# A change to a kernel

A Trainium2 kernel in Tile. Each change is traced through the code before it is run; then its result is given, and at the end why.

## The inputs

From the reference program:

~~~python
D_MODEL = 1024
BATCH = 1
SEQ = 256
DEPTH = 2
CTX_LEN = 256
GRID_W = 64
N_MIXERS = 2
FFN_DIM = 2816
N_FOURIER_GROUPS = 4
FOURIER_GROUP_DIM = D_MODEL // N_FOURIER_GROUPS
RET_HEADS = 4
RET_QK_DIM = D_MODEL // RET_HEADS
RET_V_DIM = 2 * D_MODEL // RET_HEADS
RET_QK_TOTAL = RET_HEADS * RET_QK_DIM
RET_V_TOTAL = RET_HEADS * RET_V_DIM
RET_IN_DIM = 2 * RET_QK_TOTAL + 2 * RET_V_TOTAL
RET_CHUNK = 128
ROPE_BASE = 10000.0
N_MOD = 9
NORM_EPS = 1e-6
N_FOURIER_LAYERS = (DEPTH + N_MIXERS - 1) // N_MIXERS
N_RET_LAYERS = DEPTH // N_MIXERS
D_FF = 2816
HG_DK = 128
HG_HEADS = D_MODEL // HG_DK
HG_DV = D_MODEL // HG_HEADS
HG_WK = HG_HEADS * HG_DK
HG_WV = HG_HEADS * HG_DV
HG_CHUNK = 64
ATT_PATTERNS = ((128, 1), (512, 4), (2048, 16))
ATT_GROUPS = 3
ATT_HEADS = 4
ATT_DH = 128
ATT_W = ATT_GROUPS * ATT_HEADS * ATT_DH
ATT_OUT = ATT_HEADS * ATT_DH
ROPE_THETA = 10000.0
EPS = 1e-6
P_IN = sum(SPLIT_SIZES)
_drawn_inputs = setup_inputs
def setup_inputs(seed=0):
    out = dict(first_inputs(seed))
    for name, value in second_inputs(seed + 1).items():
        if name != "x":
            out[name + "_2"] = value
    return out
def setup_inputs(seed=0):
    import zlib
    import numpy as np
    out = dict(_drawn_inputs(seed))
    spreads = {}
    factors = {'ada_b': 2.926,
     'norm_g': 4.055,
     'four_b': 8.0,
     'hgrn_lb_logits_2': 3.436,
     'attn_q_norm_2': 8.0,
     'attn_k_norm_2': 8.0}
    for name, (base, spread) in spreads.items():
        noise = np.random.default_rng([zlib.crc32(name.encode()), seed]).standard_normal(out[name].shape)
        drawn = base * np.exp(spread * noise) if base else spread * noise
        out[name] = __import__('jax').numpy.asarray(drawn.astype(out[name].dtype))
    for name, factor in factors.items():
        out[name] = (out[name] * factor).astype(out[name].dtype)
    return out
~~~

## The kernel

This version passes the check below. Parts that the changes do not touch are left out, as marked.

~~~python
import numpy as np
from collections import deque
from contextlib import ExitStack
import concourse.bass as bass
import concourse.tile as tile
from concourse import mybir
from concourse._compat import with_exitstack
F32 = mybir.dt.float32
F32R = mybir.dt.float32r
I32 = mybir.dt.int32
U8 = mybir.dt.uint8
AF = mybir.ActivationFunctionType
OP = mybir.AluOpType
# ... lines 14 to 16 left out
KT = 8
N1 = 512
N2 = 256
# ... lines 20 to 22 left out
NRAW = 4
NSLOT = 44
# ... lines 25 to 34 left out
def const_tables():
# ... lines 36 to 59 left out
    ss = np.concatenate([-s, s], axis=1).astype(f)
    t["arope"] = np.stack([cc, ss], axis=0).reshape(2, 2, 128, 128).transpose(2, 0, 1, 3).copy()
# ... lines 62 to 70 left out
    for h in (1, 2, 4, 8, 16):
        hm.append((p // (2 * h) == q // (2 * h)) & (p % (2 * h) < h) & (q % (2 * h) >= h))
    t["hmask"] = np.stack(hm).transpose(1, 0, 2).astype(f)
    return t
class Ker:
    def __init__(self, tc, I, out, plan):
        self.tc, self.nc, self.I, self.out = tc, tc.nc, I, out
        self.V, self.A, self.T = self.nc.vector, self.nc.scalar, self.nc.tensor
        self.free = deque(range(NSLOT))
        self.where = {}
# ... lines 81 to 101 stand in the diff
        self.stp = ctx.enter_context(tc.tile_pool(name="stp", bufs=2))
        self.psp = ctx.enter_context(tc.tile_pool(name="psp", bufs=NMM, space=PSUM))
        self.pax = ctx.enter_context(tc.tile_pool(name="pax", bufs=8 - NMM, space=PSUM))
    def alloc(self, shape, dt=F32):
        i = self.free.popleft()
        self.uid += 1
        t = self.ar.tile(shape, dt, name=f"s{i}_{self.uid}", tag=f"s{i}")
        self.where[id(t)] = (i, t)
        self.peak = max(self.peak, NSLOT - len(self.free))
        return t
    def rel(self, *ts):
        for t in ts:
            i, _ = self.where.pop(id(t))
            self.free.append(i)
    def tmp(self, shape, dt=F32):
        return self.tmpp.tile(shape, dt, name="tmp", tag="tmp")
    def mm(self, shape=(128, 512)):
        return self.psp.tile(list(shape), F32, name="mm", tag="mm")
    def aux(self, shape=(128, 512)):
# ... lines 121 to 127 stand in the diff
        self.rawt[i] = (t, v, n)
    def _split(self, i):
        src, raw = self.plan[i]
        if raw:
            return
        t, v, n = self.rawt.pop(i)
# ... lines 134 to 148 stand in the diff
                if self.wsplit >= (self.wget if self.hold is None else self.hold) + 3:
                    break
                self._split(self.nspl)
                self.wsplit += 1
            self.nspl += 1
    def resume(self):
        self.splim = None
        if self.plan is not None:
            self.flush()
            self.pump()
    def get(self, src, raw=False):
        self.asked.append((src, raw))
        i = self.nget
        self.nget += 1
        if self.plan is None:
            return (self.nc, self.nc) if not raw else self.nc
# ... lines 165 to 179 stand in the diff
                f()
        elif self.bg:
            if not self.quiet:
# ... lines 183 to 188 stand in the diff
        self.quiet = False
    def defer(self, fn):
        self.pend.append(fn)
    def flush(self):
        while self.pend:
            self.pend.popleft()()
    def mm3(self, ps, ah, al, bh, bl, first, last):
        T = self.T
        T.matmul(ps, ah, bh, start=first, stop=False)
        T.matmul(ps, ah, bl, start=False, stop=False)
        T.matmul(ps, al, bh, start=False, stop=last)
    def split_to(self, h, l, src):
        self.A.activation(h, src, AF.Copy)
        self.V.tensor_sub(l, src, h.bitcast(F32))
    def rsqrt(self, ms, n):
        V = self.V
        t = self.tmpp.tile([128, 3, n], F32, name="nw", tag="nw", bufs=3)
        h, y, a = t[:, 0], t[:, 1], t[:, 2]
        V.tensor_scalar(h, ms, EPS, -0.5, OP.add, OP.mult)
        V.tensor_scalar(y.bitcast(I32), h.bitcast(I32), -0.5, float(0x5f3759df - 2 ** 30 - 2 ** 22), OP.mult,
                        OP.add)
        for _ in range(3):
            V.tensor_mul(a, y, y)
            V.tensor_mul(a, a, h)
            V.scalar_tensor_tensor(y, a, 1.5, y, OP.add, OP.mult)
        return y
class Split:
    def __init__(self, K, nt, n):
        self.K, self.n, self.per = K, n, 512 // n
        self.hs, self.ls = [], []
        self.grow(nt)
    def grow(self, nt):
        K, n = self.K, self.n
        cnt = -(-nt // self.per)
        self.hs += [K.alloc([128, self.per, n], F32R) for _ in range(cnt)]
        self.ls += [K.alloc([128, self.per, n], F32R) for _ in range(cnt)]
    def h(self, k, a=0, b=None):
        return self.hs[k // self.per][:, k % self.per, a:b or self.n]
    def l(self, k, a=0, b=None):
        return self.ls[k // self.per][:, k % self.per, a:b or self.n]
    def rel(self):
        self.K.rel(*[t for t in self.hs + self.ls if t is not None])
    def rel_k(self, k):
        self.K.rel(self.hs[k], self.ls[k])
        self.hs[k] = self.ls[k] = None
class Many:
    def __init__(self, K, nt, n, dt=F32):
        self.K, self.n, self.per = K, n, 512 // n
        cnt = -(-nt // self.per)
        self.ts = [K.alloc([128, self.per, n], dt) for _ in range(cnt)]
    def __call__(self, k, a=0, b=None):
        return self.ts[k // self.per][:, k % self.per, a:b or self.n]
    def rel(self):
        self.K.rel(*self.ts)
# ... lines 243 to 252 left out
class Model(Ker):
    def consts(self):
        nc, V = self.nc, self.V
# ... lines 256 to 268 left out
        self.rb = self.cst.tile([128, N2], F32, name="rb")
# ... lines 270 to 280 left out
    def ada_first(self, ch):
        V, A, T = self.V, self.A, self.T
        w = self.I["ada_n"].rearrange("(k p) m -> p k m", p=128)
        pa = self.aux([128, 256])
        for k in range(0, KT, 2):
            r = self.get(w[:, k:k + 2, ch * D:(ch + 1) * D], raw=True)
# ... lines 287 to 292 left out
        A.activation(sb, pa, AF.Copy)
# ... lines 294 to 298 left out
        for s in range(2):
            src = pt.rearrange("p i (j q) -> p i j q", j=4)[:, :, :, s]
            V.tensor_tensor(m[:, :, :, s], src, bias, OP.add)
        self.ada_use(0, ch)
    def ada_use(self, l, ch):
        V = self.V
        g = ch // 3
        if ch % 3 == 1:
            ng = self.v("norm_g", 24 * l + 8 * g)
            for s in range(2):
                V.scalar_tensor_tensor(self.ca[:, 8 * g:8 * g + 8, s], self.mod[:, 8 * ch:8 * ch + 8, s],
                                       1.0, ng, OP.add, OP.mult)
# ... lines 311 to 313 left out
    def ada_begin(self):
        self.cb = []
        for n in ("c", "c_ctx"):
            t = [self.alloc([128, 512]) for _ in range(2)]
            src = self.I[n + "_row"]
            for i in range(2):
                self.nc.scalar.dma_start(t[i], bass.AP(tensor=src.tensor, offset=src.offset + 512 * i,
                                                       ap=[[0, 128], [1, 512]])
                                         if self.plan is not None else None)
            self.cb.append(t)
        self.bg.append(lambda: [self.A.activation(t, t, AF.Silu) for tt in self.cb for t in tt])
    def ada_steps(self, l, ch):
        V = self.V
        ns = 2 if (l == 0 or ch < 5) else 1
        st = {}
        def part(q, j):
            def f():
                if j == 0:
                    row = 9216 * l + 1024 * ch + 256 * q
                    src = self.I["ada_t"][row:row + 256].rearrange("(j p) k -> p j k", p=128)
                    st["r"] = self.get(src, raw=True)
                    if q == 0:
                        st["a"] = self.stp.tile([128, 8, 2, 2], F32, name="ada", tag="ada", bufs=2)
                r, a = st["r"], st["a"]
                for s in range(ns):
                    for i in range(2):
                        jk = self.tmpp.tile([128, 512], mybir.dt.bfloat16, name="jb", tag="jb", bufs=1)
                        V.scalar_tensor_tensor(jk, r[:, j, 512 * i:512 * i + 512], 1.0, self.cb[s][i],
                                               OP.mult, OP.mult, accum_out=a[:, 2 * q + j, s, i:i + 1])
                if q == 3 and j == 1:
                    for s in range(ns):
                        m = self.mod[:, 8 * ch:8 * ch + 8, s]
                        V.tensor_add(m, a[:, :, s, 0], a[:, :, s, 1])
                        V.tensor_add(m, m, self.v("ada_b", 72 * l + 8 * ch))
                    self.ada_use(l, ch)
            return f
        return [f for q in range(4) for f in (part(q, 0), part(q, 1)) + ((None,) if q % 2 else ())]
    def stat(self, d, c, sqs=None, scale=None, keep=False):
# ... lines 352 to 357 left out
        if scale is None:
            self.A.activation(q, src, AF.Square)
        else:
            self.A.activation(q, src, AF.Square, scale=scale)
# ... lines 362 to 378 left out
    def norm_steps(self, g, s, H, wait=0, gap=2, per=2, xa=None):
        V, A = self.V, self.A
# ... lines 381 to 384 left out
        def tiles(d0, d1):
            def f():
                if d0 == 0:
                    st["pb"] = self.aux([128, 256])
                    self.bcast(st["pb"], st["r"], 256)
                for d in range(d0, d1):
                    sc, b = self.ca[:, 8 * g + d, s:s + 1], self.mod[:, 24 * g + d, s:s + 1]
                    h, l = H.h(d, c.start, c.stop), H.l(d, c.start, c.stop)
                    if xa:
                        t = xa(d)
                        V.tensor_mul(t, t, st["pb"])
                        A.activation(h, t, AF.Identity, bias=b)
                        self.flush()
                        self.defer(lambda t=t, h=h, l=l, b=b: V.scalar_tensor_tensor(
                            l, t, b, h.bitcast(F32), OP.add, OP.subtract))
                        continue
                    t = self.tmp([128, 256])
                    V.tensor_mul(t, self.x[:, d, c], st["pb"])
                    A.activation(h, t, AF.Identity, scale=sc, bias=b)
                    f = self.tmp([128, 256])
                    V.tensor_scalar(f, t, sc, b, OP.mult, OP.add)
                    self.flush()
                    self.defer(lambda f=f, h=h, l=l: V.tensor_sub(l, f, h.bitcast(F32)))
                if d1 == KT:
                    self.flush()
                    if xa:
                        xa.rel()
            return f
        return [None] * wait + [one] + [None] * (gap - 1) + [tiles(d, d + per) for d in range(0, KT, per)]
    def gemm_t(self, ps, u, X, m, c, k0, k1, first, last, j0=0):
        wh, wl = u
        for k in range(k0, k1):
            e = slice(128 * m, 128 * m + 128)
            self.mm3(ps, wh[:, k - k0, e], wl[:, k - k0, e], X.h(k - j0, c.start, c.stop),
                     X.l(k - j0, c.start, c.stop), first and k == k0, last and k == k1 - 1)
    def gemm_n(self, ps, u, X, tt, k0=0, k1=KT):
        wh, wl = u
        for k in range(k0, k1):
            c0 = 128 * tt
            self.mm3(ps, X.h(k, c0, c0 + 128), X.l(k, c0, c0 + 128), wh[:, k - k0], wl[:, k - k0],
                     k == k0, k == k1 - 1)
    def ffn2s(self, H, wg, wu, wd, gate, g_next, mid=None, late=(1, 1, 4)):
        both = slice(0, N1)
        Gs = {}
        def up(f0, f1):
            G = Gs[f0] = Split(self, f1 - f0, N1)
            for f in range(f0, f1, 2):
                ug = self.getw(wg, 0, KT, 128 * f, 128 * f + 256)
                pg = [self.mm() for _ in range(2)]
                if f == 0:
                    self.hold = self.wget
                    uu = self.getw(wu, 0, KT, 128 * f, 128 * f + 256)
                    pu = [self.mm() for _ in range(2)]
                    for c in STREAM:
                        for u, p in ((ug, pg), (uu, pu)):
                            for m in range(2):
                                self.gemm_t(p[m][:, c], u, H, m, c, 0, KT, True, True)
                                self.tick()
                        self.drain_urgent()
                    self.hold = None
                    for m in range(2):
                        self.ffn_act(G, m, pg[m], pu[m], N1)
                    continue
                for m in range(2):
                    self.gemm_t(pg[m], ug, H, m, both, 0, KT, True, True)
                    self.tick()
                uu = self.getw(wu, 0, KT, 128 * f, 128 * f + 256)
                for m in range(2):
                    pu = self.mm()
                    self.gemm_t(pu, uu, H, m, both, 0, KT, True, True)
                    self.ffn_act(G, f - f0 + m, pg[m], pu, N1)
                    self.tick()
            self.flush()
        def down(f0, f1):
            G = Gs[f0]
            ks = ((f0, f0 + 5), (f0 + 5, f1)) if f1 - f0 > 8 else ((f0, f1),)
            for mp in range(4):
                pd = [self.mm() for _ in range(2)]
                for k0, k1 in ks:
                    u = self.getw(wd, k0, k1, 256 * mp, 256 * mp + 256)
                    for m in range(2):
                        self.gemm_t(pd[m], u, G, m, both, k0, k1, k0 == f0, k1 == f1, f0)
                        if k1 == f1:
                            self.resid(2 * mp + m, pd[m], gate, both)
                        self.tick()
            G.rel()
# ... lines 471 to 474 left out
        H.rel()
# ... lines 476 to 478 left out
        H = self.by_stream(Gs[18], 18, wd, gate, g_next, None, late)
        Gs[18].rel()
        return H
    def resid(self, d, ps, gate, c):
        for s in range(2):
            e = slice(max(c.start, STREAM[s].start), min(c.stop, STREAM[s].stop))
            if e.start < e.stop:
                self.V.scalar_tensor_tensor(self.x[:, d, e], ps[:, e.start - c.start:e.stop - c.start],
                                            gate(d, s), self.x[:, d, e], OP.mult, OP.add)
    def by_stream(self, G, f0, w, gate, g_next, evac=None, late=(1, 1, 4)):
        us = [self.getw(w, f0, f0 + 4, 0, 512)]
        self.hold = self.wget
        us.append(self.getw(w, f0, f0 + 4, 512, 1024))
        H = None
        self.quiet = True
        for s, c in enumerate(STREAM):
            xa = Many(self, KT, N2)
            for d in range(KT):
                ps = self.mm([128, 256])
                self.gemm_t(ps, us[d // 4], G, d % 4, c, f0, f0 + 4, True, True, f0)
                (evac or (lambda d, ps, c: self.resid(d, ps, gate, c)))(d, ps, c)
                self.stat(d, c)
                self.A.activation(xa(d), self.x[:, d, c], AF.Copy, scale=self.ca[:, 8 * g_next + d, s:s + 1])
                self.tick()
                if s == 1 and d == 3:
                    self.hold = None
            if s == 0:
                H = Split(self, KT, N1)
                self.urgent.extend(self.norm_steps(g_next, 0, H, 2, 2, xa=xa))
        self.drain_urgent()
        self.quiet = True
        self.urgent.extend(self.norm_steps(g_next, 1, H, *late, xa=xa))
        return H
    HALVES = ((0, 12), (12, 22))
    def ffn(self, X, wg, wu, wd, resid, after=None, shift=False):
        n = N2 + 2 if shift else N2
        cx, c = slice(0, n), slice(0, N2)
        for hi, (f0, f1) in enumerate(self.HALVES):
            G = Split(self, f1 - f0, N2)
# ... lines 518 to 550 left out
    def ffn_act(self, G, f, pg, pu, n, rb=None, shift=False):
        V, A = self.V, self.A
        sg = self.tmp([128, n])
# ... lines 554 to 590 left out
    def fourier(self, H, g_next):
        V, A, T = self.V, self.A, self.T
        th, tl, sh, sl = self.dft
        Ys = [Split(self, 0, N2) for _ in range(2)]
        steps = [(g, s) for s in range(2) for g in range(4)]
# ... lines 596 to 625 left out
        for i, (g, s) in enumerate(steps):
# ... lines 627 to 630 left out
            if i:
                two(*steps[i - 1])
        two(*steps[-1])
# ... lines 634 to 636 left out
        gate = lambda d, s: self.mod[:, 40 + d, s:s + 1]
        for i in range(2):
            u = self.getw(w, 0, 4, 512 * i, 512 * i + 512)
            for m in range(4):
# ... lines 641 to 643 left out
                self.resid(4 * i + m, ps, gate, slice(0, N1))
                self.tick()
        def evac(d, ps, c):
            s = c.start // 256
            t = self.tmp([128, 256])
            V.tensor_scalar(t, ps, self.v("four_b", d, 1), gate(d, s), OP.add, OP.mult)
# ... lines 650 to 653 left out
        H = self.by_stream(Shift, 4, w, None, g_next, evac)
        for Y in Ys:
            Y.rel()
        return H
    def ret_prep(self):
        nc, V = self.nc, self.V
        self.rr = [self.alloc([128, 2, 256]) for _ in range(2)]
# ... lines 661 to 666 left out
        nc.scalar.dma_start(t[:, 0], bass.AP(tensor=src.tensor, offset=src.offset, ap=[[0, 128], [1, 8]])
                            if self.plan is not None else None)
# ... lines 669 to 673 left out
    def ret_mask(self, hd):
        V, A = self.V, self.A
# ... lines 676 to 687 left out
        A.activation(mc, self.dist, AF.Exp, bias=nd256[:, f], scale=nd[:, f])
        t2 = self.tmp([128, 2, 256])
        A.activation(t2, self.dist, AF.Exp, bias=nd256[:, b], scale=pd[:, b])
# ... lines 691 to 693 left out
        V = self.V
# ... lines 695 to 701 left out
    def retention(self, H, before, after):
        V, A, T = self.V, self.A, self.T
        wi, wo = self.I["ret_w_in"][0], self.I["ret_w_out"][0]
        gate = lambda d, s: self.mod[:, 40 + d, s:s + 1]
        def out_proj(hd, O, last):
            for mp in range(2):
                u = self.getw(wo, 4 * hd, 4 * hd + 4, 512 * mp, 512 * mp + 512)
                for m in range(4):
                    ps = self.mm([128, 256])
                    self.gemm_t(ps, u, O, m, LAT, 0, 4, True, True)
                    self.resid(4 * mp + m, ps, gate, LAT)
                    if last:
                        after(4 * mp + m)
                    self.tick()
# ... lines 716 to 718 left out
        for hd in range(4):
            uq = self.getw(wi, 0, KT, 256 * hd, 256 * hd + 256)
            pq = [self.mm([128, 256]) for _ in range(2)]
            for m in range(2):
                self.gemm_t(pq[m], uq, H, m, LAT, 0, KT, True, True)
                self.tick()
# ... lines 725 to 729 left out
            yr, sg = [], []
            for q in range(2):
                c = 4096 + 512 * hd + 256 * q
                ug = self.getw(wi, 0, KT, c, c + 256)
                sg.append(self.alloc([128, 2, 256]))
                for m in range(2):
                    ps = self.mm([128, 256])
                    self.gemm_t(ps, ug, H, m, LAT, 0, KT, True, True)
                    A.activation(sg[q][:, m], ps, AF.Silu)
                    self.tick()
            self.drain_urgent()
            uk = self.getw(wi, 0, KT, 1024 + 256 * hd, 1280 + 256 * hd)
            pk = [self.mm() for _ in range(2)]
            for m in range(2):
                self.gemm_t(pk[m], uk, H, m, slice(0, N1), 0, KT, True, True)
                self.tick()
# ... lines 746 to 748 left out
            for m in range(2):
                A.activation(c32[:, m], pk[m][:, 256:], AF.Copy, scale=1.0 / 16)
            kh = [self.alloc([128, 2, 256], F32R) for _ in range(2)]
            kl = [self.alloc([128, 2, 256], F32R) for _ in range(2)]
# ... lines 753 to 755 left out
            def v_unit(q):
                c = 2048 + 512 * hd + 256 * q
                uv = self.getw(wi, 0, KT, c, c + 256)
                vh = [self.alloc([128, 2, 256], F32R) for _ in range(2)]
                vl = [self.alloc([128, 2, 256], F32R) for _ in range(2)]
                for tt in range(4):
                    ps = self.mm([128, 256])
                    self.gemm_n(ps, uv, H, tt)
                    self.split_to(vh[tt // 2][:, tt % 2], vl[tt // 2][:, tt % 2], ps)
                    self.tick()
                return vh, vl
            def y_unit(v):
                vh, vl = v
                y = self.alloc([128, 2, 256])
                for e in range(2):
# ... lines 771 to 776 left out
                    A.activation(y[:, e], ps, AF.Copy)
                yr.append(y)
                self.rel(*vh, *vl)
            v0 = v_unit(0)
            Ph = [self.alloc([128, 2, 256], F32R) for _ in range(2)]
            Pl = [self.alloc([128, 2, 256], F32R) for _ in range(2)]
# ... lines 783 to 799 left out
            if hd == 3:
                H.rel()
                before()
            self.rel(*Ph, *Pl)
            O = self.gnorm(yr, sg)
# ... lines 805 to 810 left out
    def gnorm(self, yr, sg):
        V, A, T = self.V, self.A, self.T
# ... lines 813 to 825 left out
        def s2():
            mu = self.stp.tile([128, 2], F32, name="mu", tag="mu", bufs=2)
            V.tensor_copy(mu, means(st["sm"]))
            st["mu"] = mu
        def s3():
            pb = self.aux([128, 256])
            self.bcast(pb, st["mu"], 256)
            sq = [self.tmp([128, 2, 256]) for _ in range(2)]
# ... lines 834 to 839 left out
            for i in range(2):
                V.tensor_mul(yr[i], yr[i], sg[i])
# ... lines 842 to 844 left out
        def s5():
# ... lines 846 to 851 left out
            self.rel(*yr, *sg)
        s1()
        self.urgent.extend([None, s2, None, s3, None, None, s4, s5])
        return O
    def shifted_begin(self, g):
        self.X = Split(self, KT, N2 + 2)
        self.Xg = lambda d: self.ca[:, 8 * g + d, 0:1]
        for d in range(KT):
            b = self.mod[:, 24 * g + d, 0:1].to_broadcast([128, 2])
            self.A.activation(self.X.h(d, N2), b, AF.Copy)
            self.V.tensor_sub(self.X.l(d, N2), b, self.X.h(d, N2).bitcast(F32))
    def final_begin(self):
        V = self.V
        self.X = Split(self, KT, N2)
# ... lines 866 to 868 left out
        self.sq2 = self.alloc([128, N2])
# ... lines 870 to 872 left out
    def final_end(self):
        self.flush()
        V = self.V
        st = {}
        def one():
# ... lines 878 to 880 left out
            t = self.stp.tile([128, 2, 2], F32, name="fr", tag="fr", bufs=1)
# ... lines 882 to 887 left out
        def two():
            pb = self.aux([128, N2])
            self.bcast(pb, self.rt, N2)
            self.A.activation(self.rb, pb, AF.Copy)
        def three():
            pb = self.aux([128, N2])
            self.bcast(pb, st["r1"], N2)
# ... lines 895 to 897 left out
        self.urgent.extend([one, None, two, three])
        return self.X
    def pre_begin(self, name, l):
        self.X = Split(self, KT, N2)
        self.Xg = lambda d: self.v(name, 8 * l + d, 1)
    def pre(self, d):
        x, g = self.x[:, d, LAT], self.Xg(d)
        h, l = self.X.h(d, 0, N2), self.X.l(d, 0, N2)
        self.A.activation(h, x, AF.Copy, scale=g)
        self.flush()
        self.defer(lambda: self.V.scalar_tensor_tensor(l, x, g, h.bitcast(F32), OP.mult, OP.subtract))
        self.stat(d, LAT, keep=True)
    def pre_end(self):
# ... lines 911 to 915 left out
        def two():
            pb = self.aux([128, N2])
            self.bcast(pb, self.rt, N2)
            self.A.activation(self.rb, pb, AF.Copy)
        self.urgent.extend([one, None, two])
        return self.X
    def b2_consts(self):
        nc, V, A = self.nc, self.V, self.A
# ... lines 924 to 929 left out
        t = [self.alloc([128, 3, 128]) for _ in range(2)]
# ... lines 931 to 946 left out
        self.lb = self.cst.tile([128, 2, 8], F32, name="lb")
        V.tensor_sub(self.lb[:, 0], w[:, 1], w[:, 1])
        V.tensor_sub(self.lb[:, 1], w[:, 3], w[:, 1])
        self.onw = self.cst.tile([128, 2, 8], F32, name="onw")
        V.tensor_scalar(self.onw.rearrange("p l k -> p (l k)"), self.v("hgrn_out_norm_2", 0, 16), 0.5, None, OP.mult)
# ... lines 952 to 958 stand in the diff
        ps = self.mm([128, 2, 256])
        for m in range(2):
            self.gemm_t(ps[:, m], u, X, m, LAT, 0, KT, True, True)
            self.tick()
        return ps
    def unit_n(self, X, n, off):
        c = self.COLS[n] + off
        u = self.getw(self.w_in, 0, KT, c, c + 256)
        ps = self.mm([128, 2, 256])
        for tt in range(2):
            self.gemm_n(ps[:, tt], u, X, tt)
            self.tick()
        return ps
    def by_r(self, dst, ps):
        self.V.tensor_tensor(dst, ps, self.rb[:, None, :].to_broadcast([128, 2, 256]), OP.mult)
# ... lines 974 to 979 stand in the diff
        for i, n in enumerate(("attn_q_norm_2", "attn_k_norm_2")):
            src = self.I[n][l]
            self.nc.scalar.dma_start(gq[i].rearrange("p g d -> p (g d)"),
                                     bass.AP(tensor=src.tensor, offset=src.offset, ap=[[0, 128], [1, 384]])
# ... lines 984 to 1012 stand in the diff
            for h in range(2):
                ps = self.mm([128, 2, 256])
# ... lines 1015 to 1028 stand in the diff
                self.splim = self.nget + 2
            u = self.getw(I["w_out_2"][l], 0, KT, 256 * mp, 256 * mp + 256)
            for m in range(2):
                ps = self.mm([128, 256])
                self.gemm_t(ps, u, Mg, m, LAT, 0, KT, True, True)
                d = 2 * mp + m
                V.tensor_add(self.x[:, d, :N2], ps, self.x[:, d, :N2])
                self.pre(d)
        self.resume()
        Mg.rel()
        return self.pre_end()
    def hgrn_in(self, l, p, X):
        V, A = self.V, self.A
        L, S, k, q, v, gt = [self.alloc([128, 2, 256]) for _ in range(6)]
        def hf(ps):
# ... lines 1044 to 1046 left out
            def f():
                for m in range(2):
                    d = 2 * p + m
                    V.tensor_scalar(z[:, m], z[:, m], self.olb[:, l, d:d + 1], self.lb[:, l, d:d + 1], OP.mult,
                                    OP.add)
                V.tensor_scalar(k, z, -1.0, 1.0, OP.mult, OP.add)
# ... lines 1053 to 1064 stand in the diff
            self.drain_urgent()
            hf(pf)
            hq(pq)
        else:
            hf(self.unit_t(X, "hf", 256 * p))
            hq(self.unit_t(X, "hq", 256 * p))
        ps = self.unit_n(X, "hi", 256 * p)
        for tt in range(2):
            A.activation(v[:, tt], ps[:, tt], AF.Copy, scale=self.rth[:, tt:tt + 1])
        ps = self.unit_t(X, "hg", 256 * p)
# ... lines 1075 to 1082 stand in the diff
        st = {}
        def halves(t, h):
            w = t.rearrange("p a (n two h) -> p (a n) two h", two=2, h=h)
            return w[:, :, 0, :], w[:, :, 1, :]
        def prep(i):
# ... lines 1088 to 1090 left out
                st["k", i] = self.alloc([128, 2, 256])
            qt, kt = st["q", i % 2], st["k", i % 2]
            if i < 2:
                A.activation(qt, L, AF.Exp)
                A.activation(kt, S, AF.Exp)
# ... lines 1096 to 1103 stand in the diff
                sl, _ = halves(S, h)
                n = 256 // h
                V.tensor_add(sl, sl, hi[:, :, h - 1:h].to_broadcast([128, n, h]))
                V.tensor_add(hi, hi, lo[:, :, h - 1:h].to_broadcast([128, n, h]))
        def prod(i):
# ... lines 1109 to 1118 left out
        def merge(i):
            ps = st.pop(("p", i))
            if i < 0:
                self.rel(k)
                c = 256 + 128 * (p % 2)
                st["at"] = self.x[:, 0:6, c:c + 128].rearrange("p (a i) t -> p a i t", a=2)
            at = st["at"]
            dg = at[:, :, 0:3:2, :]
            if i < 0:
                for a in range(2):
                    V.tensor_tensor(dg[:, a], ps[:, a], self.hm0[:, None, :].to_broadcast([128, 2, 128]),
                                    OP.mult)
            elif LEV[i] <= 16:
                for a in range(2):
                    V.copy_predicated(dg[:, a], self.hm[:, i + 1, None, :].to_broadcast([128, 2, 128]), ps[:, a])
            elif LEV[i] < 128:
                h = LEV[i]
                for r in range(0, 128, 2 * h):
                    A.activation(dg[r:r + h, :, :, r + h:r + 2 * h], ps[r:r + h, :, :, r + h:r + 2 * h], AF.Copy)
            else:
                A.activation(at[:, :, 1, :], ps[:, :, 0, :], AF.Copy)
        def out1():
            at = st["at"]
            self.rel(L, S, q, *[st.pop((c, i)) for c in "qk" for i in range(2)])
# ... lines 1143 to 1148 left out
            A.activation(o, po, AF.Copy)
# ... lines 1150 to 1153 left out
        def out2():
# ... lines 1155 to 1158 left out
            V.tensor_mul(st["o"], st["o"], gt)
            self.rel(gt)
        def out3():
# ... lines 1162 to 1166 left out
            h, lo = self.oa.hs[p], self.oa.ls[p]
            for a in range(2):
                w = self.onw[:, l, 2 * p + a:2 * p + a + 1]
                A.activation(h[:, a], o[:, a], AF.Copy, scale=w)
                V.scalar_tensor_tensor(lo[:, a], o[:, a], w, h[:, a].bitcast(F32), OP.mult, OP.subtract)
            self.rel(o)
        steps = []
        for i in range(-1, 10):
            def step(i=i):
                if 0 <= i - 1 < 8 or i == 0:
# ... lines 1177 to 1183 stand in the diff
    def attn_in(self, l, p, X):
        V, A = self.V, self.A
        self.uid += 1
        ss = self.stp.tile([128, 2, 3, 2, 2], F32, name="ss", tag="ss")
        QR = {}
        for kind in range(2):
            for g in range(3):
                tb = self.alloc([128, 2, 2, 128])
                gg = self.gq[kind][:, g, None, :]
# ... lines 1193 to 1197 left out
                ps = self.unit_n(X, ("aq", "ak")[kind], 512 * g + 256 * p)
                p4 = ps.rearrange("p t (h d) -> p t h d", h=2)
                for tt in range(2):
                    for hd in range(2):
                        jk = self.tmpp.tile([128, 128], F32, name="jk", tag="jk", bufs=2)
                        A.activation(jk, p4[:, tt, hd], AF.Square, accum_out=ss[:, kind, g, tt, hd:hd + 1])
# ... lines 1204 to 1212 left out
                QR[kind, g] = qr
        vv = []
        for g in range(3):
            ps = self.unit_n(X, "av", 512 * g + 256 * p)
            v = self.alloc([128, 2, 256])
# ... lines 1218 to 1224 stand in the diff
        QT = {}
        def norm():
            rt = self.rt
            w = self.stp.tile([128, 3, 2], F32, name="aw", tag="aw")
            V.tensor_mul(w[:, 0], rt, rt)
            V.tensor_scalar(w[:, 0], w[:, 0], 1.0 / 128, None, OP.mult)
            s4 = ss.rearrange("p k g t h -> p (k g) t h")
            V.tensor_tensor(s4, s4, w[:, 0, None, :, None].to_broadcast([128, 6, 2, 2]), OP.mult)
            y = self.rsqrt(ss.rearrange("p k g t h -> p (k g t h)"), 24)
# ... lines 1234 to 1236 left out
        def diag(kind, g):
            def f():
                qr = QR[kind, g]
                V.tensor_tensor(qr, qr, ss[:, kind, g, :, :, None].to_broadcast([128, 2, 2, 128]), OP.mult)
            return f
        def turn(kind, g):
            def f():
                qr = QR.pop((kind, g))
                pt = self.mm([128, 2, 2, 128])
                for hd in range(2):
                    for tt in range(2):
                        T.transpose(pt[:, hd, tt], qr[:, tt, hd], self.ident)
                self.rel(qr)
                t = self.alloc([128, 2, 256])
                A.activation(t, pt.rearrange("p h t q -> p h (t q)"), AF.Copy)
                QT[kind, g] = t
            return f
        BL = ((0, 0, 1), (1, 0, 0), (1, 1, 1))
        def scores(hd):
            def f():
                sm = [self.alloc([128, 3, 128]) for _ in range(3)]
                mx = self.stp.tile([128, 8], F32, name="mx", tag="mx")
                for i, (tb, sb, mk) in enumerate(BL):
                    ps = self.mm([128, 3, 128])
                    for g in range(3):
                        T.matmul(ps[:, g], QT[0, g][:, hd, 128 * tb:128 * tb + 128],
                                 QT[1, g][:, hd, 128 * sb:128 * sb + 128], start=True, stop=True)
                    V.tensor_tensor_reduce(sm[i].rearrange("p g s -> p (g s)"), ps.rearrange("p g s -> p (g s)"),
                                           self.amask[:, mk].rearrange("p g s -> p (g s)"), 1.0, -3e38,
                                           OP.add, OP.max, mx[:, i:i + 1])
                V.tensor_tensor(mx[:, 1:2], mx[:, 1:2], mx[:, 2:3], OP.max)
                V.tensor_scalar(mx[:, 0:2], mx[:, 0:2], -1.0, None, OP.mult)
                st["sm", hd], st["mx", hd] = sm, mx
            return f
        def soft(hd):
            def f():
                sm, mx = st["sm", hd], st["mx", hd]
                for i in range(3):
                    w = sm[i].rearrange("p g s -> p (g s)")
                    tb = min(i, 1)
                    A.activation(w, w, AF.Exp, bias=mx[:, tb:tb + 1], accum_out=mx[:, 3 + i:4 + i])
                V.tensor_add(mx[:, 4:5], mx[:, 4:5], mx[:, 5:6])
                V.reciprocal(mx[:, 6:8], mx[:, 3:5])
                for i in range(3):
                    V.tensor_scalar(sm[i], sm[i], mx[:, 6 + min(i, 1):7 + min(i, 1)], None, OP.mult)
                if hd == 1:
                    self.rel(*QT.values())
            return f
        def turnp(hd):
            def f():
                sm = st.pop(("sm", hd))
                pt = []
                for i, (tb, sb, mk) in enumerate(BL):
                    ps = self.mm([128, 3, 128])
                    for g in range(3):
                        T.transpose(ps[:, g], sm[i][:, g], self.ident)
                    t = self.alloc([128, 3, 128])
                    A.activation(t, ps, AF.Copy)
                    pt.append(t)
                self.rel(*sm)
                st["pt", hd] = pt
            return f
        def outs(hd):
            def f():
                if hd == 0:
                    st["po"] = self.aux([128, 2, 256])
                po, pt = st["po"], st.pop(("pt", hd))
                c = slice(128 * hd, 128 * hd + 128)
                for g in range(3):
                    T.matmul(po[:, hd, :128], vv[g][:, 0, c], pt[0][:, g], start=g == 0, stop=g == 2)
                for g in range(3):
                    for i in (1, 2):
                        T.matmul(po[:, hd, 128:], vv[g][:, i - 1, c], pt[i][:, g],
                                 start=(g == 0 and i == 1), stop=(g == 2 and i == 2))
                self.rel(*pt)
                if hd == 1:
                    self.ob.grow(2)
                    self.split_to(self.ob.hs[p], self.ob.ls[p], po)
                    self.rel(*vv)
            return f
        steps = [norm]
        order = [(k, g) for g in range(3) for k in range(2)]
# ... lines 1319 to 1325 stand in the diff
        a = np.ascontiguousarray(a).reshape(-1, 128)
        return a.T
    vecs = np.concatenate([cols(inp[n]) for n, _ in VEC], axis=1)
    xT = np.concatenate([np.asarray(inp["x"])[0].T, np.asarray(inp["ctx"])[0].T], axis=1)
    aw = np.asarray(inp["ada_w"])
# ... lines 1331 to 1348 left out
def body(M, stop):
    I, out = M.I, M.out
# ... lines 1351 to 1359 left out
    H = Split(M, KT, N1)
    steps = M.norm_steps(0, 0, H)
    M.ada_first(0)
    steps[0]()
    M.ada_first(1)
    M.urgent.extend(steps[1:])
    M.drain_urgent()
    M.urgent.extend(M.norm_steps(0, 1, H, gap=1, per=4))
    half = [lambda d, s, j=j: M.cm[:, 8 * j + d, s:s + 1] for j in range(2)]
    for ch in range(2, 8):
        M.bg.extend(M.ada_steps(0, ch))
    H = M.ffn2s(H, *w(0, 0), half[0], 1, M.dft_load, (5, 2, 2))
    if upto == 0:
        return dump()
    H = M.fourier(H, 2)
    if upto == 1:
        return dump()
    for l, ch in ((0, 8), (1, 0), (1, 1), (1, 2), (1, 3)):
        M.bg.extend(M.ada_steps(l, ch))
    H = M.ffn2s(H, *w(0, 1), half[1], 0)
    if upto == 2:
        return dump()
    for ch in range(4, 9):
        M.bg.extend(M.ada_steps(1, ch))
    H = M.ffn2s(H, *w(1, 0), half[0], 1, M.ret_prep, (2, 1, 4))
    while M.bg:
        M.tick()
# ... lines 1387 to 1389 left out
    M.retention(H, lambda: M.shifted_begin(2), M.pre)
# ... lines 1391 to 1404 left out
    for l in range(2):
# ... lines 1406 to 1419 left out
        else:
            M.ffn(X, *ww(2), M.resid_half, lambda d: M.nc.sync.dma_start(ov[:, d], M.x[:, d, :N2]))
@with_exitstack
def program(ctx, tc, I, out, stop=None):
    M = Model(Dummy(), I, out, None)
    M.cst = M.raw = M.wsp = M.tmpp = M.ar = M.stp = M.psp = M.pax = Dummy()
    body(M, stop)
    plan = M.asked
    M = Model(tc, I, out, plan)
    M.pools(ctx)
    ctx.enter_context(tc.manual_schedule())
    body(M, stop)
    if DEBUG:
        print("slots used", M.peak)
DEBUG = False
def kernel(**inputs):
# ... lines 1436 to 1439 left out
    I = {n: nc.dram_tensor("in_" + n, a.shape, mybir.dt.from_np(a.dtype), kind="ExternalInput").ap()
         for n, a in arrays.items()}
    out = nc.dram_tensor("out_xT", (D, N2), F32, kind="ExternalOutput").ap()
# ... lines 1443 to 1446 left out
~~~

## The check

Each version is built for the chip and then run in the instruction-level simulator with its race detector on. The run must end, and the outputs must be finite and agree with the reference within bounds. A version can fail by a data race, a semaphore race, a deadlock, NaN or inf, wrong values, a read of memory that it has not written, or a refusal by the build. The simulator fills memory that was never written with NaN and refuses most reads of bytes that still belong to an earlier tile. Tile gives a tile its slot at its first write; tiles of one tag take their slots in the order in which the code first writes them, while other ready work may be reordered; a deadlock over slots is found when the kernel is built. The race detector takes semaphore waits and drains, with what follows from them, as order. Queue order serves between TensorE's matmuls and transposes, except in the row-tile case below; on another engine it does not order a compute instruction's write after an earlier compute instruction's read, whatever the distance. It also counts as data races, when nothing orders them, two engines on one PSUM bank and 32-partition quadrant, reads included; two matmuls from different row tiles of one tiling mode into one bank and quadrant; and two Pool instructions in which different Q7 cores both read or both write the same 16 partitions, the cores being counted from each operand's start partition. A wait on an engine's compute instruction covers its earlier compute instructions. Most reads of SBUF or PSUM bytes last written under another tensor's name are refused, padding included.

## Change 1, to the kernel above

~~~diff
--- before.py
+++ after.py
@@ -81,21 +81,23 @@
         self.peak = 0
         self.plan = plan
         self.asked = []
+        self.nraw, self.rawi = NRAW, 0
         self.ndma = self.nspl = self.nget = 0
         self.wget, self.wsplit, self.hold = -1, 0, None
         self.rawt, self.splt = {}, {}
         self.bg = deque()
         self.urgent = deque()
         self.pend = deque()
-        self.soon = deque()
-        self.peaks = []
+        self.subs = deque()
+        self.chains = []
+        self.turn = 0
         self.uid = 0
         self.quiet = False
         self.splim = None
     def pools(self, ctx):
         tc = self.tc
         self.cst = ctx.enter_context(tc.tile_pool(name="cst", bufs=1))
-        self.raw = ctx.enter_context(tc.tile_pool(name="raw", bufs=NRAW))
+        self.raw = ctx.enter_context(tc.tile_pool(name="raw", bufs=1))
         self.wsp = ctx.enter_context(tc.tile_pool(name="wsp", bufs=3))
         self.tmpp = ctx.enter_context(tc.tile_pool(name="tmpp", bufs=4))
         self.ar = ctx.enter_context(tc.tile_pool(name="ar", bufs=1))
@@ -121,7 +123,8 @@
         return self.pax.tile(list(shape), F32, name="aux", tag="aux")
     def _dma(self, i):
         src, raw = self.plan[i]
-        t = self.raw.tile([128, 2048], F32, name="raw", tag="raw")
+        t = self.raw.tile([128, 2048], F32, name="raw", tag=f"raw{self.rawi}")
+        self.rawi = (self.rawi + 1) % self.nraw
         n = src.shape[1] * src.shape[2]
         v = t[:, :n].rearrange("p (k c) -> p k c", k=src.shape[1])
         self.nc.sync.dma_start(v, src)
@@ -134,15 +137,18 @@
         wh = self.wsp.tile([128, 2048], F32R, name="wh", tag="wh")
         wl = self.wsp.tile([128, 2048], F32R, name="wl", tag="wl")
         self.A.activation(wh[:, :n], t[:, :n], AF.Copy)
-        self.V.tensor_sub(wl[:, :n], t[:, :n], wh[:, :n].bitcast(F32))
+        self.subs.append((i, lambda: self.V.tensor_sub(wl[:, :n], t[:, :n], wh[:, :n].bitcast(F32))))
         k = src.shape[1]
         self.splt[i] = (wh[:, :n].rearrange("p (k c) -> p k c", k=k),
                         wl[:, :n].rearrange("p (k c) -> p k c", k=k))
+    def flush_subs(self):
+        while self.subs:
+            self.subs.popleft()[1]()
     def pump(self):
-        while self.ndma < min(len(self.plan), self.nget + NRAW):
+        while self.ndma < min(len(self.plan), self.nget + self.nraw):
             self._dma(self.ndma)
             self.ndma += 1
-        while self.nspl < min(self.ndma, self.nget - 1 + NRAW):
+        while self.nspl < min(self.ndma, self.nget - 1 + self.nraw):
             if not self.plan[self.nspl][1]:
                 if self.splim is not None and self.nspl >= self.splim:
                     break
@@ -165,15 +171,16 @@
         assert self.plan[i] == (src, raw) or str(self.plan[i]) == str((src, raw))
         if not raw:
             self.wget += 1
+        self.flush_subs()
         self.pump()
+        if self.subs and self.subs[0][0] <= i:
+            self.flush_subs()
         if raw:
             return self.rawt.pop(i)[1]
         return self.splt.pop(i)
     def getw(self, w, k0, k1, c0, c1):
         return self.get(w.rearrange("(k p) m -> p k m", p=128)[:, k0:k1, c0:c1])
     def tick(self):
-        while self.soon:
-            self.soon.popleft()()
         if self.urgent:
             f = self.urgent.popleft()
             if f:
@@ -183,6 +190,18 @@
                 f = self.bg.popleft()
                 if f:
                     f()
+        elif self.chains:
+            self.turn += 1
+            n = len(self.chains)
+            if n > 1 or self.turn % self.LONE == 0:
+                self.advance(self.turn % min(n, self.WIDE))
+        self.flush_subs()
+    LONE, WIDE = 1, 2
+    def advance(self, i):
+        c = self.chains[i]
+        c.popleft()()
+        if not c:
+            self.chains.pop(i)
     def drain_urgent(self):
         while self.urgent:
             self.tick()
@@ -952,7 +971,7 @@
         self.olb = self.cst.tile([128, 2, 8], F32, name="olb")
         V.tensor_scalar(self.olb, self.lb, -1.0, 1.0, OP.mult, OP.add)
     COLS = dict(hq=0, hf=1024, hi=2048, hg=3072, aq=4096, ak=5632, av=7168, ga=8704, gb=9728)
-    MIX = (("H", 0), ("H", 1), ("A", 0), ("H", 2), ("H", 3), ("A", 1), ("G", 0))
+    MIX = (("H", 0), ("A", 0), ("H", 1), ("H", 2), ("A", 1), ("H", 3), ("G", 0))
     def unit_t(self, X, n, off):
         c = self.COLS[n] + off
         u = self.getw(self.w_in, 0, KT, c, c + 256)
@@ -974,6 +993,8 @@
     def mixer(self, l, X):
         V, A, T, I = self.V, self.A, self.T, self.I
         self.w_in = I["w_in_2"][l]
+        if self.nraw == NRAW:
+            self.nraw, self.rawi = NRAW - 1, self.rawi % (NRAW - 1)
         self.oa = Split(self, 0, N2)
         self.ob = Split(self, 0, N2)
         gq = [self.alloc([128, 3, 128]) for _ in range(2)]
@@ -984,29 +1005,32 @@
                                      if self.plan is not None else None)
         self.gq = gq
         for kind, p in self.MIX:
-            self.peaks.append((kind, p, NSLOT - len(self.free))) if DEBUG else 0
             if kind == "H":
                 self.hgrn_in(l, p, X)
             elif kind == "A":
                 self.attn_in(l, p, X)
             else:
                 self.rel(*gq)
-                sg = [Many(self, KT, N2) for _ in range(2)]
+                wide = self.raw.tile([128, 4, 2, N2], F32, name="gate", tag=f"raw{NRAW - 1}")
+                sg = [[wide[:, mp] for mp in range(4)], []]
                 for b in range(2):
                     for mp in range(4):
                         ps = self.unit_t(X, ("ga", "gb")[b], 256 * mp)
-                        t = sg[b].ts[mp]
+                        if b:
+                            sg[b].append(self.alloc([128, 2, N2]))
+                        t = sg[b][mp]
                         self.by_r(t, ps)
                         A.activation(t, t, AF.Tanh, scale=0.5)
         X.rel()
-        while self.bg:
-            self.tick()
+        while self.chains:
+            self.turn += 1
+            self.advance(self.turn % min(len(self.chains), 2))
         for mp in range(4):
             u = self.getw(I["w_branch_a_2"][l], 0, KT, 256 * mp, 256 * mp + 256)
             ps = self.mm([128, 2, 256])
             for m in range(2):
                 self.gemm_t(ps[:, m], u, self.oa, m, LAT, 0, KT, True, True)
-            V.scalar_tensor_tensor(sg[0].ts[mp], sg[0].ts[mp], 1.0, ps, OP.add, OP.mult)
+            V.scalar_tensor_tensor(sg[0][mp], sg[0][mp], 1.0, ps, OP.add, OP.mult)
         Mg = Split(self, KT, N2)
         for mq in range(2):
             u = self.getw(I["w_branch_b_2"][l], 0, 4, 512 * mq, 512 * mq + 512)
@@ -1015,14 +1039,13 @@
                 for m in range(2):
                     self.gemm_t(ps[:, m], u, self.ob, 2 * h + m, LAT, 0, 4, True, True)
                 mp = 2 * mq + h
-                V.scalar_tensor_tensor(sg[1].ts[mp], sg[1].ts[mp], 1.0, ps, OP.add, OP.mult)
-                V.tensor_add(sg[0].ts[mp], sg[0].ts[mp], sg[1].ts[mp])
-                A.activation(Mg.hs[mp], sg[0].ts[mp], AF.Copy, scale=0.5)
-                V.scalar_tensor_tensor(Mg.ls[mp], sg[0].ts[mp], 0.5, Mg.hs[mp].bitcast(F32), OP.mult, OP.subtract)
+                V.scalar_tensor_tensor(sg[1][mp], sg[1][mp], 1.0, ps, OP.add, OP.mult)
+                V.tensor_add(sg[0][mp], sg[0][mp], sg[1][mp])
+                A.activation(Mg.hs[mp], sg[0][mp], AF.Copy, scale=0.5)
+                V.scalar_tensor_tensor(Mg.ls[mp], sg[0][mp], 0.5, Mg.hs[mp].bitcast(F32), OP.mult, OP.subtract)
         self.oa.rel()
         self.ob.rel()
-        sg[0].rel()
-        sg[1].rel()
+        self.rel(*sg[1])
         self.pre_begin("ffn2_norm_2", l)
         for mp in range(4):
             if mp == 3:
@@ -1053,12 +1076,12 @@
                 V.tensor_scalar(S, k, 1.2e-38, None, OP.max)
                 A.activation(L, z, AF.Ln)
                 A.activation(S, S, AF.Ln)
-            self.soon.append(f)
+            f()
         def hq(ps):
             self.by_r(q, ps)
             s = self.tmp([128, 2, 256])
             A.activation(s, q, AF.Tanh, scale=0.5)
-            self.soon.append(lambda: V.scalar_tensor_tensor(q, s, 1.0, q, OP.add, OP.mult))
+            V.scalar_tensor_tensor(q, s, 1.0, q, OP.add, OP.mult)
         if p == 0:
             pf = self.unit_t(X, "hf", 256 * p)
             pq = self.unit_t(X, "hq", 256 * p)
@@ -1075,8 +1098,8 @@
         self.by_r(gt, ps)
         s = self.tmp([128, 2, 256])
         A.activation(s, gt, AF.Tanh, scale=0.5)
-        self.soon.append(lambda: V.scalar_tensor_tensor(gt, s, 1.0, gt, OP.add, OP.mult))
-        self.bg.extend(self.hgrn_steps(l, p, L, S, k, q, v, gt))
+        V.scalar_tensor_tensor(gt, s, 1.0, gt, OP.add, OP.mult)
+        self.chains.append(deque(self.hgrn_steps(l, p, L, S, k, q, v, gt)))
     def hgrn_steps(self, l, p, L, S, k, q, v, gt):
         V, A, T = self.V, self.A, self.T
         LEV = (1, 2, 4, 8, 16, 32, 64, 128)
@@ -1096,8 +1119,6 @@
             else:
                 A.activation(halves(qt, h)[1], halves(L, h)[1], AF.Exp)
                 A.activation(halves(kt, h)[0], halves(S, h)[0], AF.Exp)
-            if i >= 1:
-                merge(i - 2)
             V.tensor_mul(halves(qt, h)[1], halves(qt, h)[1], halves(q, h)[1])
             if h < 128:
                 lo, hi = halves(L, h)
@@ -1177,7 +1198,7 @@
                     prod(i - 1)
                 if 0 <= i < 8:
                     prep(i)
-                if i >= 8:
+                if i >= 1:
                     merge(i - 2)
             steps.append(step)
         return steps[1:] + [out1, out2, out3]
@@ -1218,7 +1239,7 @@
             for tt in range(2):
                 A.activation(v[:, tt], ps[:, tt], AF.Copy, scale=self.rt[:, tt:tt + 1])
             vv.append(v)
-        self.bg.extend(self.attn_steps(p, ss, QR, vv))
+        self.chains.append(deque(self.attn_steps(p, ss, QR, vv)))
     def attn_steps(self, p, ss, QR, vv):
         V, A, T = self.V, self.A, self.T
         st = {}
@@ -1319,7 +1340,7 @@
         steps.append(lambda: (diag(*order[0])(), diag(*order[1])()))
         for i, o in enumerate(order):
             steps.append(lambda i=i, o=o: (turn(*o)(), diag(*order[i + 2])() if i + 2 < 6 else None))
-        steps += [scores(0), soft(0), scores(1), turnp(0), soft(1), outs(0), turnp(1), outs(1)]
+        steps += [scores(0), soft(0), turnp(0), scores(1), outs(0), soft(1), turnp(1), outs(1)]
         return steps
 def small_inputs(inp):
     def cols(a):
~~~

### Trace

1. The hunks in order.
 - `__init__`: adds `nraw`, `rawi`, `subs`, `chains`, `turn`; drops `soon`, `peaks`.
 - `pools`: pool `raw` goes to bufs=1. `_dma`: tags `raw0..raw3`, picked by `rawi`.
 - `_split`: the `wl` subtraction is queued in `subs`. `pump` uses `self.nraw`.
 - `get`, `tick`: flush `subs`. `tick` advances one of two `chains`.
 - `MIX`: new order H0 A0 H1 H2 A1 H3 G.
 - `mixer`: ring 4 to 3; gate a in one tile `wide` on tag `raw3`; gate b in four slots.
 - `hgrn_in`: three delayed operations run at once.
 - `hgrn_steps`: `merge(i - 2)` leaves `prep` and follows it.
 - `attn_steps`: `turnp(0)` and `outs(0)` come earlier.

2. SBUF of `raw`. Before, one tag with 4 buffers of 2048 fp32, 8 KiB each. Now four tags with 1 buffer each. `wide` is 4·2·256 = 2048 fp32, also 8 KiB. No growth.

3. Does the ring change hand a load the wrong slot? Let the mixer start with `nget` = n, loads n..n+3 placed at j mod 4, and `rawi` = n mod 4 = r.
 - r=0: loads sit in 0,1,2,3; loads n+4, n+5, n+6 go to 0,1,2.
 - r=1: loads sit in 1,2,3,0; next 1,2,0.
 - r=2: loads sit in 2,3,0,1; next 2,0,1.
 - r=3: `rawi` becomes 0; loads sit in 3,0,1,2; next 0,1,2.
 Each new load lands on the oldest remaining load of ring 0..2. Load n+4 is issued once `nget` = n+2, when the splits of n and n+1 have been requested. A load that must wait holds only the sync queue, while the split's readers run on ScalarE and VectorE. No cycle.

4. Who owns `raw3` when `wide` is first written? Only one load of n..n+3 sits there. The G units come after 44 weight units of the mixer (four H of four, two A of nine, 34 in fact: 16 + 18). Corrected: 34 gets, still far past n+3, so that load has been split and its subtraction flushed. In layer 1 `nraw` is already 3, the branch is skipped, and the tag's previous tile is layer 0's `wide`, last read while `Mg` is built. `by_r(t, ps)` writes all of `wide[:, mp]` before `A.activation(t, t, AF.Tanh...)` and before the later branch-a read. Same name, no gap. PSUM input with SBUF `rb` gives one PSUM operand, legal.

5. Can a matmul read `wl` before the deferred subtraction? `get(i)` runs `self.flush_subs()`, then `pump`, then `if self.subs and self.subs[0][0] <= i`. Indices in `subs` ascend. Weight i is either split in an earlier pump, and flushed at the start, or in this pump, and flushed by the condition. `t`, `wh`, `wl`, `n` are locals of each `_split` call, so the lambda binds no later value. `wsplit >= ... + 3` keeps splits two ahead of the current weight, within wsp's 3 buffers; the reused pair's matmuls are already written earlier in the code. Sound.

6. Chains by hand. H has ten steps plus three, 13; A has 1+1+6+8 = 16. A unit ticks twice.
 - A0's 18 ticks: H0's 13 steps end.
 - H1's 8 ticks: A0 at 8.
 - H2's 8: A0 at 12, H1 at 4.
 - A1's 18: A0 ends after 7 ticks with H1 at 7; the other 11 bring H1 to 12 and H2 to 6.
 - H3's 8: H1 ends, H2 at 9, A1 at 4.
 - G's 16: H2 ends, A1 at 11, H3 at 5; the final loop drains both.
 H finishes in order 0,1,2,3 and A in order 0,1, so `self.oa.hs[p]` and `self.ob.hs[p]` index the right growth.

7. Scratch `self.x[:, 0:6, c:c + 128]` with c = 256 + 128·(p%2). Pairs alive together are H1/H2 and H2/H3, of opposite parity. H0 ends before H2, and H1 before H3. No clobbering.

8. Does moving `merge` break a value? Step 1 now does prod(0), prep(1), merge(-1). `ps` comes from step 0's prod(-1). Releasing `k` after prep is only later. Step 8 gives merge(6), step 9 merge(7). The ascending order stays, and with it `merge(-1)` ahead of every `copy_predicated`.

9. Attention order: `turnp(0)` follows `soft(0)`, `outs(0)` has `pt` 0, and QT is released in `soft(1)` after `scores(1)`. Two `mx` tiles fit tag bufs=2. `po` in one bank: each accumulation group closes before the next `start`, and the Trainium skill (PSUM) says `first_mm` clears bits, not data, so the finished parts stay. Fine.

10. PSUM tags. H1 and H2 hold one pending product each, plus the unit's `ps` and a new product: four `mm`. `ffn2s` already holds two `pg` and two `pu`, four. `aux` has `po` across steps, and whether H's `out1` uses `aux` is left out; its evacuation `A.activation(o, po, AF.Copy)` is in the same step anyway.

11. Slots, 44. At A1's start: X 8, gq 2, oa 2; A0 after `scores(1)`: QT 6, vv 3, pt 3, sm 3 = 15; H1 9 (k gone); H2 6. Total 42, and `tb` makes 43. One of the unit's two ticks runs `outs(0)`, releasing 3, before `qr`. Next `soft(1)` frees 6. It fits by one. At G: X 8, oa up to 8, ob up to 4, gate b 4, plus chains, lower thanks to `wide`. Whether the two tiles of `b2_consts` outlive it is left out, so no refusal can be derived.

12. Immediate `f()`, `q` and `gt` updates only move their VectorE work, and the two `Ln` activations of `f()` on ScalarE, earlier, each after the writes it reads; Tile adds the wait.

13. Nothing printed fails. The riskiest new access is gate a in `raw3`, closed by `self.rawi % (NRAW - 1)` with the ring of three; the thinnest margin is the slot count of step 11. The forecast is a pass.

Verdict before the run: it passes the check (chance of passing: 71 in 100).

### Result

The version deadlocked.

~~~text
DeadlockException: Deadlock detected!
Tile raw_747 (needed by I-748, InstDMACopy from kernel.py::130) is waiting for a slot of tag 'raw1' of pool 'raw' (bufs=1); all of that tag's slots are held by raw_373.
If the tiles on a line above must be live at the same time, raise bufs= for their tag or give some of them another tag.
  line 1464, in kernel: with tile.TileContext(nc) as tc:
~~~

## Trying a fix

The load of raw_747, issued in _dma, waits for tag raw1, held by raw_373. Likely these are loads 17 and 13 (both 1 mod 4), counting eight ada_first loads, wg 8, wu 9, ada 10 and 11, wg 12, ada 13, wu 14, ada 15, wg 16, wu 17. A part(q, 0) gets load 13; get(14) comes before part(q, 1) reads it again. That pump splits 17, the second weight ahead. The split waits on ScalarE for the load, ffn_act comes behind it, and VectorE likely waits there before part(q, 1). One tag with four buffers let 17 take the slot of 14, already split; tag=f"raw{self.rawi}" demands that of 13. Slots must be reusable out of order. One shared tag gives that, and wide can take one of its four while loads run three ahead.

~~~diff
--- before.py
+++ after.py
@@ -82,5 +82,5 @@
         self.plan = plan
         self.asked = []
-        self.nraw, self.rawi = NRAW, 0
+        self.nraw = NRAW
         self.ndma = self.nspl = self.nget = 0
         self.wget, self.wsplit, self.hold = -1, 0, None
@@ -98,5 +98,5 @@
         tc = self.tc
         self.cst = ctx.enter_context(tc.tile_pool(name="cst", bufs=1))
-        self.raw = ctx.enter_context(tc.tile_pool(name="raw", bufs=1))
+        self.raw = ctx.enter_context(tc.tile_pool(name="raw", bufs=NRAW))
         self.wsp = ctx.enter_context(tc.tile_pool(name="wsp", bufs=3))
         self.tmpp = ctx.enter_context(tc.tile_pool(name="tmpp", bufs=4))
@@ -124,6 +124,5 @@
     def _dma(self, i):
         src, raw = self.plan[i]
-        t = self.raw.tile([128, 2048], F32, name="raw", tag=f"raw{self.rawi}")
-        self.rawi = (self.rawi + 1) % self.nraw
+        t = self.raw.tile([128, 2048], F32, name="raw", tag="raw")
         n = src.shape[1] * src.shape[2]
         v = t[:, :n].rearrange("p (k c) -> p k c", k=src.shape[1])
@@ -994,6 +993,5 @@
         V, A, T, I = self.V, self.A, self.T, self.I
         self.w_in = I["w_in_2"][l]
-        if self.nraw == NRAW:
-            self.nraw, self.rawi = NRAW - 1, self.rawi % (NRAW - 1)
+        self.nraw = NRAW - 1
         self.oa = Split(self, 0, N2)
         self.ob = Split(self, 0, N2)
@@ -1012,5 +1010,5 @@
             else:
                 self.rel(*gq)
-                wide = self.raw.tile([128, 4, 2, N2], F32, name="gate", tag=f"raw{NRAW - 1}")
+                wide = self.raw.tile([128, 4, 2, N2], F32, name="gate", tag="raw")
                 sg = [[wide[:, mp] for mp in range(4)], []]
                 for b in range(2):
~~~

With loads 13, 15, 16 and 17 in four interchangeable slots, load 17 no longer needs part(q, 1). In the mixer three loads plus wide fill the four; a load behind wide waits only for a weight whose split and subtraction are already queued. The pool stays at four times 8 KiB. Tag order places wide between two loads, harmlessly by this count. The remaining risk is a hidden second fault: the arena's 44 slots and the mm tiles under two chains. Chance of passing: 77 in 100.

The patched version passed the check.

The run confirms that one tag with four buffers removes the deadlock, and shows no second fault; the patched version was not run on a chip. The load numbers rest on left-out lines about what stands first in `bg`, as the try's "likely" says. That VectorE waits for ScalarE in `ffn_act` is inferred too, because most of that function is left out. The patch cures the fault. It gives up the four rotating tags and keeps `wide` in the pool with three loads ahead in the mixer. The five edits were tested only together.

## Why change 1 failed

The rule that decides is that a load in a rotation of single-buffer tags can take only its own tag's buffer, once that buffer's last reader is done, whatever else is free. It comes from `tag=f"raw{self.rawi}"` with `bufs=1`, applied from the first load.

Before the change, one tag of `NRAW` buffers protected these lines: a load took any released buffer, so a late `part(q, 1)` held up one buffer and not the next load in turn.

On a chip. The build stops while the instructions are being ordered, so no program exists and nothing reaches a chip.

The trace in hindsight. Step 3 went wrong: "A load that must wait holds only the sync queue, while the split's readers run on ScalarE and VectorE. No cycle." It examined only the switch inside `mixer`, and treated every load as a weight split ahead of use. Step 2 stopped at byte totals. No step visited `ada_steps` or ran the first `ffn2s`, although the four single-buffer tags apply from the first load. Step 13's "Nothing printed fails" falls with step 3.

The printed code showed the risk: `pump` issues load j+4 inside `get(j)`, before a raw tile j is read, and a later `_split` can put that load's activation on ScalarE ahead of `ffn_act`. Five `bg` entries per two quarters against two ticks per weight `get` can put a `get` between the two parts.

Step 4's "44 weight units" was wrong and its own correction to 34 is right. That `wide` can live in the `raw` pool stands too: in the patched version it does, under the shared tag.

To carry over. When a tag with several buffers is split into single-buffer tags used in rotation, check from the first load on whether any tile outlives later ones. Follow the load that needs its slot through the in-order engine queues back to that tile's last reader.
